# A change to a kernel

A Trainium2 kernel in raw Bass. Each change is traced through the code before it is run; then its result is given, and at the end why.

## The inputs

From the reference program:

~~~python
D_MODEL = 2048
BATCH = 1
SEQ = 256
DEPTH = 1
HEAD_DIM = 128
SB_HEADS = 8
DSA_HEADS = 8
IDX_HEADS = 16
IDX_DIM = 64
TOPK_MAX = 256
D_FF = 5632
CONV_WIDTH = 3
Q_BLOCK = 128
ROPE_THETA = 10000.0
NORM_EPS = 1e-6
N_MOD = 6
SB_WIDTH = SB_HEADS * HEAD_DIM
DSA_WIDTH = DSA_HEADS * HEAD_DIM
IDX_Q_WIDTH = IDX_HEADS * IDX_DIM
IN_SPLIT_SIZES = (SB_WIDTH, SB_WIDTH, SB_WIDTH, DSA_WIDTH, DSA_WIDTH, DSA_WIDTH,
                  IDX_Q_WIDTH, IDX_DIM, IDX_HEADS, D_MODEL, D_MODEL)
IN_WIDTH = 3 * SB_WIDTH + 3 * DSA_WIDTH + IDX_Q_WIDTH + IDX_DIM + IDX_HEADS + 2 * D_MODEL
N_META = 16
CONV_W = D_MODEL // 2
N_CONV_GROUPS = 16
CONV_K = 3
RWKV_W = D_MODEL // 2
HEAD_N = 64
N_RWKV_HEADS = RWKV_W // HEAD_N
DECAY_LORA = 96
AAA_LORA = 96
GATE_LORA = 256
FFN_K = 3
RMS_EPS = 1e-6
GN_EPS = 64e-5
DECAY_SCALE = math.exp(-0.5)
CONV_COLS = 3 * CONV_W
RWKV_COLS = 3 * RWKV_W + DECAY_LORA + AAA_LORA + GATE_LORA
IN_COLS = CONV_COLS + RWKV_COLS
def setup_inputs(seed=0):
    out = dict(first_inputs(seed))
    for name, value in second_inputs(seed + 1).items():
        if name != "x":
            out[name + "_2"] = value
    return out
def setup_inputs(seed=0):
    import zlib
    import numpy as np
    out = dict(_drawn_inputs(seed))
    spreads = {}
    factors = {'conv_b': 4.674,
     'w_decay_up_2': 8.0,
     'a_up_2': 3.4,
     'k_k_2': 8.0,
     'ln_x_w_2': 2.995,
     'ln_x_b_2': 7.735}
    for name, (base, spread) in spreads.items():
        noise = np.random.default_rng([zlib.crc32(name.encode()), seed]).standard_normal(out[name].shape)
        drawn = base * np.exp(spread * noise) if base else spread * noise
        out[name] = jnp.asarray(drawn.astype(out[name].dtype))
    for name, factor in factors.items():
        out[name] = (out[name] * factor).astype(out[name].dtype)
    return out
~~~

## The kernel

This version passes the check below. Parts that the changes do not touch are left out, as marked.

~~~python
import math
from contextlib import ExitStack
import numpy as np
import concourse.bass as bass
from concourse import mybir
F32 = mybir.dt.float32
F32R = mybir.dt.float32r
I32 = mybir.dt.int32
ACT = mybir.ActivationFunctionType
ALU = mybir.AluOpType
AX = mybir.AxisListType.X
P = 128
D = 2048
WORK = 18432
KD = D // P
T = 256
META = 16
# ... lines 18 to 26 left out
SLOT = KH * UNIT
NSLOT = 4
LATE = 512
NLATE = 4 * D // LATE
# ... lines 31 to 46 left out
KW = W // P
# ... lines 48 to 64 left out
CONSTS = [("ident", P), ("tri", P), ("heads", P), ("past", 384), ("seen", 384), ("invf", 2), ("sign", 2),
          ("strict", L), ("incl", L), ("first", L)] + [(f"level{b}", L) for b in LEVELS]
STREAM = [("ada", 1, 32, 4, 1), ("sb", 4, 6, 3, 1), ("ki", 1, 2, 2, 3), ("qi", 1, 8, 4, 1), ("dsa", 4, 6, 3, 1),
          ("merge", 8, 6, 3, 1), ("wo", 4, 4, 4, 1), ("up", 11, 8, 4, 1), ("down", 11, 4, 4, 1),
          ("conv2", 4, 6, 3, 1), ("rkv", 3, 8, 4, 1), ("lora", 1, 4, 4, 2),
          ("mix2", 2, 8, 4, 1), ("up2", 11, 8, 4, 1), ("down2", 11, 4, 4, 1)]
PLAN = {p[0]: p for p in STREAM}
# ... lines 72 to 79 left out
    count, before = [0] * NSLOT, {}
    for name, iters, units, slots, dmas in STREAM:
        before[name] = list(count)
# ... lines 83 to 86 left out
    count, before = 0, {}
# ... lines 88 to 94 left out
def first(i):
    return isinstance(i, int) and i == 0
class Steps:
    def __init__(self, eng, sem):
        self.eng, self.sem, self.base, self.i, self.per, self.n = eng, sem, 0, 0, 0, 0
    def begin(self, i, per=None):
        if first(i) or (per is not None and self.per == 0):
            self.base, self.n = self.base + self.n, 0
        if first(i) and per is None:
            self.i, self.per = 0, 0
        else:
            self.i, self.per = i, self.n if per is None else per
        self.n = 0
    def end(self):
        assert self.per == 0 or self.n == self.per, (self.n, self.per)
    def leave(self, count):
        self.base, self.i, self.per, self.n = self.base + count * self.per, 0, 0, 0
    def mark(self, ins):
        self.n += 1
        ins.then_inc(self.sem, 1)
    def wait(self):
        self.eng.wait_ge(self.sem, self.base + self.i * self.per + self.n)
# ... lines 117 to 131 left out
def build(nc, A, out):
    before, unit0 = landed_before(), units_before()
    with ExitStack() as ctx:
# ... lines 135 to 141 left out
        def sem(name):
            return ctx.enter_context(nc.semaphore(name))
        bank = ctx.enter_context(nc.psum_tensor("bank", [P, 8, 512], F32))
        ring = sb("ring", [P, NSLOT, SLOT])
        whi_at = cursor[0]
        whi = sb("whi", [P, 2, SLOT], F32R)
        wlo = sb("wlo", [P, 2, SLOT], F32R)
# ... lines 149 to 155 left out
        fT = sb("fT", [P, KD, NT], at=hhi_at)
# ... lines 157 to 170 left out
        late_ring = sb("late_ring", [P, NSLOT, LATE], at=xhi_at)
# ... lines 172 to 186 left out
        def const(name):
            lo, hi = cw[name]
            return consts[:, lo:hi]
# ... lines 190 to 201 left out
            return views
        def tile(t, i):
            return t[:, i, :] if isinstance(i, int) else t[:, bass.ds(i, 1), :].rearrange("p a n -> p (a n)")
        def weights(slot, k, n):
            return ring[:, slot, 0:k * n].rearrange("p (k n) -> p k n", k=k)
        def parts(u, k, n):
            return tuple(w[:, u % 2, 0:k * n].rearrange("p (k n) -> p k n", k=k) for w in (whi, wlo))
        params_in, consts_in, pos_in = sem("params_in"), sem("consts_in"), sem("pos_in")
        x_loaded = sem("x_loaded")
        landed = [sem(f"landed{s}") for s in range(NSLOT)]
        hi_done, lo_done, used = sem("hi_done"), sem("lo_done"), sem("used")
        x_hi, x_lo = sem("x_hi"), sem("x_lo")
        tile_done = sem("tile_done")
        h_scaled, h_hi, h_lo = sem("h_scaled"), sem("h_hi"), sem("h_lo")
        y_hi, y_lo = sem("y_hi"), sem("y_lo")
        ada_used, ada_summed = sem("ada_used"), sem("ada_summed")
        late_landed = [sem(f"late_landed{n}") for n in range(NSLOT)]
        late_used, late_summed = sem("late_used"), sem("late_summed")
        lora_landed, gate_landed = sem("lora_landed"), sem("gate_landed")
        phase_done = sem("phase_done")
        act_step, dve_step, pool_step = sem("act_step"), sem("dve_step"), sem("pool_step")
        ones_set = sem("ones_set")
        stored = sem("stored")
        squared, summed, rooted, normed, shifted = (sem(n) for n in ("squared", "summed", "rooted", "normed", "shifted"))
        z_done, s_done, o_done, zm_done, sp_done, l_done, d_done, w_done = (
            sem(n) for n in ("z_done", "s_done", "o_done", "zm_done", "sp_done", "l_done", "d_done", "w_done"))
        q_read, k_read, v_read, q2_read, k2_read, v2_read = (
            sem(n) for n in ("q_read", "k_read", "v_read", "q2_read", "k2_read", "v2_read"))
        angle_done, sines, dots_done, relu_done, relu_used = (
# ... lines 231 to 236 stand in the diff
        meta_loaded = sem("meta_loaded")
        b_copied, x_read = sem("b_copied"), sem("x_read")
        c_copied, own_done, lora_ready, tap2_done, silu2_done = (
            sem(n) for n in ("c_copied", "own_done", "lora_ready", "tap2_done", "silu2_done"))
        kk_squared, kk_summed, kk_floored, kk_rooted = (sem(n) for n in ("kk_squared", "kk_summed", "kk_floored", "kk_rooted"))
        cum_done, exps_done, feat_done, n_raw, g0_done, t0_raw, t0_ready, nm_ready, w1_raw, w1_ready, tg_raw, tg_ready = (
            sem(n) for n in ("cum_done", "exps_done", "feat_done", "n_raw", "g0_done", "t0_raw", "t0_ready", "nm_ready",
                             "w1_raw", "w1_ready", "tg_raw", "tg_ready"))
        task_done, tok_read, mat_read, x_raw, x_ready, u_raw, u_ready, h_raw, h_ready, y_raw, pair_done = (
            sem(n) for n in ("task_done", "tok_read", "mat_read", "x_raw", "x_ready", "u_raw", "u_ready", "h_raw", "h_ready",
                             "y_raw", "pair_done"))
        mean_raw, centred, y_squared, var_raw, var_read, gate_tiles = (
            sem(n) for n in ("mean_raw", "centred", "y_squared", "var_raw", "var_read", "gate_tiles"))
        loraup_tiles, loraup_evac = sem("loraup_tiles"), sem("loraup_evac")
        evac = {n: sem(f"{n}_evac") for n, *_ in STREAM}
        def arrived(eng, phase, u, i):
            _, _, units, slots, dmas = PLAN[phase]
            n = 16 * dmas
            eng.wait_ge(landed[u % slots], before[phase][u % slots] + n * (u // slots + 1) + i * (n * (units // slots)))
        def multiplied(eng, phase, u, i):
            eng.wait_ge(used, twice(phase, u, i) + 2)
        def twice(phase, u, i):
            return i * (2 * PLAN[phase][2]) + 2 * (unit0[phase] + u)
        def half_of(t, u, h, n):
            return t[:, u % 2, h * SLOT // 2:(h * SLOT + n) // 2]
        def round_unit(phase, u, i, n=SLOT):
            arrived(nc.scalar, phase, u, i)
            for h in range(2):
                if unit0[phase] or u >= 2 or not isinstance(i, int) or i:
                    nc.scalar.wait_ge(used, twice(phase, u, i) + (h - 3))
                nc.scalar.activation(half_of(whi, u, h, n), ring[:, u % PLAN[phase][3], h * n // 2:(h + 1) * n // 2], ACT.Copy)\
                    .then_inc(hi_done, 1)
        def rest_unit(phase, u, i, n=SLOT):
            for h in range(2):
                nc.vector.wait_ge(hi_done, twice(phase, u, i) + (h + 1))
                nc.vector.tensor_tensor(half_of(wlo, u, h, n), ring[:, u % PLAN[phase][3], h * n // 2:(h + 1) * n // 2],
                                        half_of(whi, u, h, n).bitcast(F32), ALU.subtract).then_inc(lo_done, 1)
        def is_split(pe, phase, u, h, i):
            pe.wait_ge(lo_done, twice(phase, u, i) + (h + 1))
        KI_N = KH * 144
        def ahead(split, phase, i, last):
            for u in range(2):
                if last:
                    if phase in AFTER:
# ... lines 281 to 286 stand in the diff
            xunit0[name] = n_x
            n_x += PLAN[name][1] * PLAN[name][2]
        def x_number(phase, u, i):
            return i * PLAN[phase][2] + (xunit0[phase] + u)
        def x_buf(t, u, n):
            return t[:, u % 2, 0:n]
        def round_x(phase, u, i, srcs):
            if isinstance(i, int) and i == 0 and u < 2:
                pass
            else:
                nc.scalar.wait_ge(used, twice(phase, u, i) - 2)
            at = 0
            for src in srcs:
                n = src.shape[-1]
                last = nc.scalar.activation(xhi[:, u % 2, at:at + n], src, ACT.Copy)
                at += n
            last.then_inc(x_hi, 1)
        def rest_x(phase, u, i, srcs):
            nc.vector.wait_ge(x_hi, x_number(phase, u, i) + 1)
            at = 0
            for src in srcs:
                n = src.shape[-1]
                last = nc.vector.tensor_tensor(xlo[:, u % 2, at:at + n], src, xhi[:, u % 2, at:at + n].bitcast(F32), ALU.subtract)
                at += n
            last.then_inc(x_lo, 1)
        def threefold(out_ap, a, b, start, stop):
            kw = dict(skip_group_check=True)
            nc.tensor.matmul(out_ap, a[0], b[0], start=start, stop=False, **kw)
            nc.tensor.matmul(out_ap, a[0], b[1], start=False, stop=False, **kw)
            return nc.tensor.matmul(out_ap, a[1], b[0], start=False, stop=stop, **kw)
# ... lines 317 to 335 left out
        late_acc = work[:, WORK - LATE:WORK]
        acc = work[:, 0:2 * D].rearrange("p (b n) -> p b n", b=2)
        past, seen = const("past"), const("seen")
        gates_at = 2 * 8 * T + KD * T + 2 * KD * T
        gates = work[:, gates_at:gates_at + 4 * T].rearrange("p (a t) -> p a t", a=4)
        assert gates_at + 4 * T <= WORK - LATE
# ... lines 342 to 350 left out
        temp8, temp8b = fT[:, 0:KW, :], fT[:, KW:KD, :]
        def pair_tiles(par):
            t = (fT, other)[par]
# ... lines 354 to 357 left out
        hflat = fT[:].rearrange("p k t -> p (k t)")
# ... lines 359 to 364 left out
        TOLD = {name: n * KD for n, name in enumerate(("wo", "down", "g_final", "mixed", "down2", "result"))}
# ... lines 366 to 371 left out
        def _(sp):
# ... lines 373 to 377 left out
            def phase(name, units):
                _, count, per, slots, _ = PLAN[name]
                def read(u, i):
                    return (ada_used, i * per + (u + 1)) if name == "ada" else (lo_done, twice(name, u, i) + 2)
                def body(i):
                    for u in range(per):
                        if first(i) and u < slots:
# ... lines 385 to 391 left out
                for s in range(slots):
                    free[s] = read(per - slots + s, count - 1)
# ... lines 394 to 398 left out
            def halves_of(name, w, col0, step):
                slots = PLAN[name][3]
# ... lines 401 to 427 left out
            phase("wo", row_units(A["w_o"]))
# ... lines 429 to 431 left out
            phase("down", row_units(A["w_down"]))
# ... lines 433 to 452 left out
            phase("down2", row_units(A["w_down_2"]))
            for q in range(4):
                k = slice(q * KD // 4, (q + 1) * KD // 4)
                sp.wait_ge(tile_done, TOLD["result"] + k.stop)
# ... lines 457 to 488 left out
        def scaled(dst, src, g, n):
            def apply(k):
                nc.vector.scalar_tensor_tensor(dst[:, k, :], src[:, k, :], g[:, k:k + 1], rms[:, 0:n], ALU.mult, ALU.mult)\
                    .then_inc(tile_done, 1)
            return apply
        handed = {"act": 0, "dve": 0}
        def hand_act(n, shift=None):
            m = handed["act"]
            handed["act"] += 1
            for k in range(KD):
                nc.scalar.wait_ge(h_scaled, KD * m + k + 1)
                if shift is None:
                    ins = nc.scalar.activation(hhi[:, k, 0:n], hT[:, k, 0:n], ACT.Copy)
# ... lines 502 to 524 left out
        x1 = res[:, :, META:NT]
        h1 = (hhi[:, :, 0:T], hlo[:, :, 0:T])
        @block.tensor
        def _(pe):
# ... lines 529 to 534 left out
            for b in range(2):
                pe.wait_ge(ada_used, (b + 1) * KD)
                for m in range(KD):
                    last = nc.tensor.matmul(bank[:, 1, b * KD + m:b * KD + m + 1], acc[:, b, m * P:(m + 1) * P],
                                            ones[:, 0:1], start=True, stop=True)
                last.then_inc(ada_summed, 1)
            def late_sum(b):
                pe.wait_ge(late_used, b * KD + KD)
                for m in range(LATE // P):
                    col = b * (LATE // P) + (LATE_AT + m)
# ... lines 545 to 552 left out
            def project(phase, n, i, token_major, dst):
                for quarter in range(4):
                    half = quarter // 2
                    if first(i) and n == 0 and phase == "sb":
# ... lines 557 to 559 left out
                    for t in range(2):
                        tt = slice(t * P, (t + 1) * P)
                        for k in halves(quarter):
# ... lines 563 to 567 left out
                            last = threefold(bank[:, dst, t * T:(t + 1) * T], a, b, kk_ == 0 and t == 0,
# ... lines 569 to 574 left out
            def sb(i, head=True, tail=True):
                if head:
                    if not first(i):
# ... lines 578 to 587 left out
                if not first(i):
# ... lines 589 to 591 left out
                if tail:
                    for e in range(2):
                        pe.wait_ge(sp_done, i * 2 + (e - 1))
                        sp_ = s_e[:, e, :]
                        nc.tensor.matmul(bank[:, 6 + e, 0:T], const("tri"), sp_[:, 0:T], start=True, stop=False)
                        nc.tensor.matmul(bank[:, 6 + e, P:T], ones[:], sp_[:, T:384], start=False, stop=True)
                        nc.tensor.matmul(bank[:, 6 + e, T:384], const("tri"), sp_[:, T:384], start=True, stop=True)\
                            .then_inc(s_done, 1)
                if head:
                    if not first(i):
# ... lines 602 to 615 left out
            for quarter in range(4):
                half = quarter // 2
                is_split(pe, "ki", half, quarter % 2, 0)
                w = [half_of(x, half, quarter % 2, KI_N).rearrange("p (k n) -> p k n", k=KH // 2) for x in (whi, wlo)]
                tiles_in = [(k, quarter * (KH // 2) + k) for k in range(KH // 2)]
                for k, kk_ in tiles_in:
                    threefold(bank[:, 6, 0:T], [x[:, k, 0:P] for x in w], [x[:, kk_, :] for x in h1], kk_ == 0, kk_ == KD - 1)
                for t in range(2):
                    for k, kk_ in tiles_in:
                        last = threefold(bank[:, 7, t * IDX_HEADS:(t + 1) * IDX_HEADS],
# ... lines 626 to 628 left out
            def pair_of_tiles(phase, s, i, rhs, width, free):
                for quarter in range(4):
                    half = quarter // 2
                    if first(i) and s == 0 and phase in ("up", "conv2", "up2"):
# ... lines 633 to 635 left out
                    for t in range(2):
# ... lines 637 to 639 left out
                        for k in halves(quarter):
                            last = threefold(bank[:, q, 0:width], [x[:, k, t * P:(t + 1) * P] for x in w],
# ... lines 642 to 658 left out
            def dsa(i, head=True, tail=True):
                if head:
                    if not first(i):
# ... lines 662 to 671 left out
                if not first(i):
# ... lines 673 to 675 left out
                if tail:
                    for e in range(2):
                        pe.wait_ge(probs_done, i * 2 + (e - 1))
                        for n in range(3):
                            last = nc.tensor.transpose(bank[:, 6 + e, n * P:(n + 1) * P], s_c[:, e, n * P:(n + 1) * P],
                                                       const("ident"))
                        last.then_inc(turned, 1)
                if head:
                    if not first(i):
# ... lines 685 to 694 left out
            def merge(i):
                def free(q):
                    if not first(i):
                        pe.wait_ge(merge_read[q // 2], i * 2 + (q % 2 - 1))
                for s in range(2):
                    for h in range(2):
                        is_split(pe, "merge", s, h, i)
                        w = parts(s, KW, UNIT)
                        for t in range(2):
                            if h == 0:
                                free(2 * s + t)
                            for k in halves(h):
                                last = threefold(bank[:, 2 * s + t, 0:T], [x[:, k, t * P:(t + 1) * P] for x in w],
                                                 [x[:, s * KW + k, :] for x in (yhi, ylo)], k == 0, k == KW - 1)
                        last.then_inc(used, 1)
                if not first(i):
                    pe.wait_ge(merge_read[3], i * 2)
                    late_sum(i + 7)
                for s in (2, 3):
                    for quarter in range(4):
# ... lines 715 to 717 left out
                        for t in range(2):
                            if quarter == 0:
                                free(2 * s + t)
                            for k in halves(quarter):
                                last = threefold(bank[:, 2 * s + t, 0:T], [x[:, k, t * P:(t + 1) * P] for x in w],
                                                 [x[:, half * KH + k, :] for x in h1], half == 0 and k == 0,
                                                 half == 1 and k == KH - 1)
                        last.then_inc(used, 1)
            repeat(pe, 8, merge)
            pe.wait_ge(merge_read[3], 16)
            late_sum(NLATE - 1)
            phase_end(pe, 6)
            def linear(phase, src, free=None):
                _, count, per, _, _ = PLAN[phase]
                def body(i):
                    def bank_free(q):
                        if not first(i):
                            if free:
                                free(i, q)
                            else:
                                pe.wait_ge(evac[phase], i * per + (q + 1 - per))
                    for s in range(per // 2):
                        pair_of_tiles(phase, s, i, *src(s), bank_free)
                repeat(pe, count, body)
            def by_rows(phase):
                _, count, per, _, _ = PLAN[phase]
                def body(i):
                    for u in range(per):
                        pe.wait_ge(x_lo, x_number(phase, u, i) + 1)
# ... lines 747 to 758 stand in the diff
            phase_end(pe, 8, meet=False)
            handed_on[0] += 1
            linear("up", lambda s: (h1, T))
            phase_end(pe, 9)
            by_rows("down")
            phase_end(pe, 10, meet=False)
            norm_pe(pe, T, free=(tile_done, TOLD["down"] + 2))
            phase_end(pe, 11, meet=False)
            norm_pe(pe, NT)
            phase_end(pe, 12, meet=False)
            handed_on[0] += 1
            hboth = (hhi, hlo)
            linear("conv2", lambda s: (hboth, NT), free=lambda i, q: pe.wait_ge((b_copied, c_copied, x_read)[q // 2], i * 2 + (q % 2 - 1)))
            phase_end(pe, 13)
            linear("rkv", lambda s: (hboth, NT))
            phase_end(pe, 14)
            linear("lora", lambda s: (hboth, NT))
            pe.wait_ge(lora_landed, 32)
            pe.wait_ge(lora_ready, 2)
            for u in range(2):
                for j in range(KW):
                    if u == 0:
                        if j == 0:
                            pe.wait_ge(evac["lora"], 4)
                    else:
                        pe.wait_ge(loraup_evac, j + 1)
                    nc.tensor.matmul(bank[:, j, 0:NT], ring[0:LORA, 2, u * W + j * P:u * W + (j + 1) * P],
                                     wdad[0:LORA, u, :], start=True, stop=True).then_inc(loraup_tiles, 1)
            for j in range(KW):
                pe.wait_ge(kk_squared, 1)
                pe.wait_ge(loraup_evac, KW + j + 1)
                nc.tensor.matmul(bank[:, j, 0:NT], const("heads"), temp8[:, j, :], start=True, stop=True).then_inc(kk_summed, 1)
# ... lines 791 to 796 left out
            def recur(i, par):
                cum, cumc, cpm, Ep, Em, Epm, k2, bb, kt, bt, rkr, vt, AR, ecm, mids = pair_tiles(par)
                rows = [slice(0, RN), slice(RN, P)]
                def task(n):
# ... lines 801 to 805 left out
                    if n < 3:
                        src = (kt, bt, vt)[n]
                        for c in range(NC):
                            last = nc.tensor.transpose(bank[0:L, b, c * P:(c + 1) * P], chunk(src, c), const("ident"))
# ... lines 810 to 815 left out
                    else:
                        last = nc.tensor.matmul(bank[:, b, 0:NT], const("heads"), rkr, start=True, stop=True)
# ... lines 818 to 825 left out
                for e in range(2):
                    pe.wait_ge(g0_done, i * 2 + (e + 1))
                    for c in range(NC):
                        last = nc.tensor.transpose(bank[0:L, 2 + e, c * L:(c + 1) * L], G[0:L, e, c * L:(c + 1) * L],
                                                   const("ident")[0:L, 0:L])
# ... lines 831 to 896 left out
            for j in range(KW):
                nc.tensor.matmul(bank[:, j, 0:NT], const("heads"), zr[:, j, :], start=True, stop=True).then_inc(mean_raw, 1)
            for j in range(KW):
                pe.wait_ge(y_squared, j + 1)
                nc.tensor.matmul(bank[:, j, 0:NT], const("heads"), kk[:, j, :], start=True, stop=True).then_inc(var_raw, 1)
# ... lines 902 to 907 left out
            def mix(i):
                for u in range(8):
                    pe.wait_ge(x_lo, x_number("mix2", u, i) + 1)
                    w = parts(u, 2, W)
                    for k in range(2):
                        is_split(pe, "mix2", u, k, i)
                        for m in range(KW):
                            if not first(i) and u == 0 and k == 0:
                                pe.wait_ge(evac["mix2"], i * KW + (m + 1 - KW))
                            last = threefold(bank[:, m, 0:NT], [x[:, k, m * P:(m + 1) * P] for x in w],
# ... lines 918 to 930 left out
            by_rows("down2")
            phase_end(pe, 22, meet=False)
            norm_pe(pe, T, free=(tile_done, TOLD["down2"] + 2))
            phase_end(pe, 23)
        @block.scalar
        def _(act):
# ... lines 937 to 941 left out
            norm_act(act, x1, T, step)
# ... lines 943 to 950 left out
            def overlapped(body, count, per):
                body(0, tail=False)
                with act.Fori(1, count - 1) as i:
                    step.begin(i - 1, per)
                    body(i)
                    step.end()
                step.begin(count - 2, per)
# ... lines 958 to 961 left out
            def attended(i, o_sem, yT):
                act.wait_ge(o_sem, i * 2)
                for e in range(2):
                    if e == 0:
                        nc.scalar.activation(tile(yT, i * 2 - 2), bank[:, 3, 0:T], ACT.Copy)
                    else:
                        nc.scalar.activation(tile(yT, i * 2 - 1), bank[:, 3, T:2 * T], ACT.Copy)
# ... lines 969 to 1002 left out
            def dsa(i, head=True, tail=True, last=False):
# ... lines 1004 to 1016 left out
                if tail:
                    for e in range(2):
                        act.wait_ge(turned, i * 2 + (e - 1))
                        nc.scalar.activation(s_f[:, e, :], bank[:, 6 + e, 0:384], ACT.Copy).then_inc(turned_read, 1)
# ... lines 1021 to 1024 left out
            overlapped(dsa, 4, 0)
            phase_end(act, 5)
            nc.scalar.activation(yhi[:], work[:, 0:KD * T].rearrange("p (k t) -> p k t", k=KD), ACT.Copy).then_inc(y_hi, 1)
            def merge(i, last):
                for u in range(2, 6):
                    round_unit("merge", u, i)
                if not first(i):
                    act.wait_ge(merged, i * 2)
                for s in (2, 3):
                    if s == 3:
                        ahead(round_unit, "merge", i, last)
                    multiplied(act, "merge", 2 * s - 1, i)
                    for t in range(2):
                        nc.scalar.activation(gates[:, 2 * s + t - 4, :], bank[:, 2 * s + t, 0:T], ACT.Sigmoid)\
                            .then_inc(merge_read[s], 1)
            rotated(act, 8, merge)
            phase_end(act, 6)
            def by_rows_act(phase, src):
                _, count, per, _, _ = PLAN[phase]
                def body(i, last):
                    if first(i):
                        for u in range(2):
                            round_x(phase, u, i, src(u, i))
                    for u in range(2, per):
                        round_x(phase, u, i, src(u, i))
                        round_unit(phase, u, i)
                    for u in range(2):
                        if not last:
                            round_x(phase, u, i + 1, src(u, i + 1))
                            round_unit(phase, u, i + 1)
# ... lines 1055 to 1060 stand in the diff
            hand_act(T, mod[:, 3, :])
            phase_end(act, 8)
            def linear_act(phase, read):
                _, count, per, _, _ = PLAN[phase]
                def body(i, last):
                    for s in range(per // 2):
                        if s < per // 2 - 1:
                            round_unit(phase, 2 * s + 2, i)
                            round_unit(phase, 2 * s + 3, i)
                        elif phase != "lora":
                            ahead(round_unit, phase, i, last)
                        read(s, i)
                rotated(act, count, body)
            def up(s, i):
                if s == 0 and not first(i):
                    act.wait_ge(acted, i * 4)
                multiplied(act, "up", 2 * s + 1, i)
                for t in range(2):
                    q = 2 * s + t
                    f = 4 * i + (2 * (s // 2) + t + (KF if s % 2 else 0))
                    nc.scalar.activation(cv[:, q, 0:T], bank[:, q, 0:T], ACT.Identity, scale=pcol("conv_w", 4 * KF + f),
                                         bias=pcol("conv_b", f)).then_inc(tap_done, 1)
                if s % 2:
                    for t in range(2):
                        act.wait_ge(evac["up"], i * 8 + (2 * s - 2 + t + 1))
                        nc.scalar.activation(sa[:, s - 1 + t, :], cv[:, 2 * s - 2 + t, 0:T], ACT.Silu).then_inc(silu_done, 1)
            linear_act("up", up)
            phase_end(act, 9)
            by_rows_act("down", lambda u, i: [tile(actT, i * 4 + u)])
            phase_end(act, 10, meet=False)
            norm_act(act, x1, T, step, ready=(tile_done, TOLD["down"]))
# ... lines 1092 to 1094 left out
            norm_act(act, res, NT, step, ready=(tile_done, TOLD["g_final"]))
            hand_act(NT)
            phase_end(act, 12)
            def conv2(s, i):
                if s < 2:
                    if s == 0 and not first(i):
                        act.wait_ge(evac["conv2"], i * 2)
                    multiplied(act, "conv2", 2 * s + 1, i)
                    for t in range(2):
                        nc.scalar.activation((bs, cs)[s][:, t, :], bank[:, 2 * s + t, 0:NT], ACT.Copy)\
# ... lines 1105 to 1107 left out
            def rkv(s, i):
                multiplied(act, "rkv", 2 * s + 1, i)
                for t in range(2):
# ... lines 1111 to 1113 left out
                    nc.scalar.activation(tile(zr, f), bank[:, q, 0:NT], ACT.Copy, scale=m).then_inc(own_done, 1)
# ... lines 1115 to 1119 left out
            def lora(s, i):
                multiplied(act, "lora", 2 * s + 1, i)
                for dst, src, m in lora_parts[2 * s:2 * s + 2]:
                    nc.scalar.activation(dst, src, ACT.Copy, scale=m).then_inc(own_done, 1)
# ... lines 1124 to 1135 left out
            def decays(i, par):
# ... lines 1137 to 1142 left out
                nc.scalar.activation(vt, tile(zr, i + 2 * KW), ACT.Copy).then_inc(exps_done, 1)
            def recur(i, par, last):
                nl = len(LEVELS)
                for e in range(2):
                    act.wait_ge(t0_raw, i * 2 + (e + 1))
                    nc.scalar.activation(TT[0:L, e, :], bank[0:L, 2 + e, 0:NT], ACT.Copy).then_inc(t0_ready, 1)
                for l in range(nl):
                    for e in range(2):
                        n = 2 * l + e
                        act.wait_ge(w1_raw, i * 2 * nl + (n + 1))
                        nc.scalar.activation(W1[0:L, e, :], bank[0:L, e, 0:NT], ACT.Copy).then_inc(w1_ready, 1)
                        if n < 3:
                            act.wait_ge(task_done, i * 10 + (n + 1))
                            dst = (tokK, tokB, tokV)[n]
                            nc.scalar.activation(dst[0:L, :, :].rearrange("p a t -> p (a t)"), bank[0:L, 6 + n % 2, :], ACT.Copy)\
# ... lines 1158 to 1160 left out
                for c in range(NC):
                    act.wait_ge(x_raw, i * NC + (c + 1))
                    nc.scalar.activation(Xs[0:L, :].rearrange("p (a v) -> p a v", a=2), bank[0:L, 0:2, 0:RN], ACT.Copy).then_inc(x_ready, 1)
                act.wait_ge(y_raw, i + 1)
                y = tile(zr, i)
                nc.scalar.activation(y[0:RN, :], bank[0:RN, 4, 0:NT], ACT.Copy)
                nc.scalar.activation(y[RN:P, :], bank[RN:P, 5, 0:NT], ACT.Copy).then_inc(pair_done, 1)
# ... lines 1168 to 1181 left out
            def mix(i, last):
                def src(u):
                    return [yconv[:, k, :] if k < KW else zr[:, k - KW, :] for k in (2 * u, 2 * u + 1)]
                if first(i):
# ... lines 1186 to 1198 left out
            norm_act(act, fT, NT, step, ready=(evac["mix2"], 0))
            phase_end(act, 19, meet=False)
            norm_act(act, res, NT, step, ready=(tile_done, TOLD["mixed"]))
            hand_act(NT)
            phase_end(act, 20)
            def up2(s, i):
                if s == 0 and not first(i):
                    act.wait_ge(evac["up2"], i * 8)
                if s % 2 == 0:
                    multiplied(act, "up2", 2 * s + 1, i)
                    for t in range(2):
                        nc.scalar.activation(cv[:, 2 * s + t, 0:T], bank[:, 2 * s + t, HALO:T + HALO], ACT.Copy,
# ... lines 1211 to 1217 left out
            by_rows_act("down2", lambda u, i: [tile(actT, i * 4 + u)])
            phase_end(act, 22, meet=False)
            norm_act(act, fT[:, :, 0:T], T, step, ready=(tile_done, TOLD["down2"]))
            phase_end(act, 23)
        @block.vector
        def _(dve):
# ... lines 1224 to 1236 left out
            for n in range(4):
# ... lines 1238 to 1241 left out
                step(nc.vector.tensor_scalar(angles[:, 0, :], posf, const("invf")[:, f:f + 1], None, ALU.mult))
# ... lines 1243 to 1251 left out
            for b in range(2):
                for k in range(KD):
                    u = b * KD + k
                    arrived(dve, "ada", u, 0)
                    if k == 0:
                        ins = nc.vector.tensor_scalar(acc[:, b, :], ring[:, u % NSLOT, :], cact[:, k:k + 1], None, ALU.mult)
                    else:
                        dve.wait_ge(ada_used, u)
                        ins = nc.vector.scalar_tensor_tensor(acc[:, b, :], ring[:, u % NSLOT, :], cact[:, k:k + 1],
                                                             acc[:, b, :], ALU.mult, ALU.add)
# ... lines 1262 to 1268 left out
            norm_dve_handing(dve, x1, gain[:, 0, :], T, step, mod[:, 0, :])
            dve.wait_ge(sines, 4)
            step(nc.vector.tensor_scalar(tabs128[:, 0, 0:T], tabs128[:, 0, 0:T], const("sign")[:, 0:1], None, ALU.mult))
            nc.vector.tensor_scalar(tabs64[:, 0, :], tabs64[:, 0, :], const("sign")[:, 1:2], None, ALU.mult)
# ... lines 1273 to 1275 left out
            def late(b, j0, j1):
                for j in range(j0, j1):
# ... lines 1278 to 1280 left out
                    if j == 0:
                        if not first(b):
# ... lines 1283 to 1288 left out
            def overlapped(body, count, per):
                body(0, tail=False)
                with dve.Fori(1, count - 1) as i:
                    step.begin(i - 1, per)
                    body(i)
                    step.end()
                step.begin(count - 2, per)
# ... lines 1296 to 1299 left out
            def sb(i, head=True, tail=True, last=False):
# ... lines 1301 to 1308 left out
                if head:
                    multiplied(dve, "sb", 1, i)
# ... lines 1311 to 1319 left out
                if head:
                    late(i, 3, 6)
                    rest_unit("sb", 5, i)
                    multiplied(dve, "sb", 3, i)
# ... lines 1324 to 1330 left out
                if head:
                    late(i, 6, KD if last else 11)
                    ahead(rest_unit, "sb", i, last)
                    multiplied(dve, "sb", 5, i)
# ... lines 1335 to 1353 left out
            multiplied(dve, "ki", 1, 0)
            rope(kiT, bank[:, 6, 0:T], T, tabs64, 32, evac["ki"], 1)
            nc.vector.tensor_copy(small[:, 0:2 * IDX_HEADS], bank[:, 7, 0:2 * IDX_HEADS]).then_inc(evac["ki"], 1)
            for q in range(8):
# ... lines 1358 to 1362 left out
                multiplied(dve, "qi", q // 2 * 2 + 1, 0)
# ... lines 1364 to 1390 left out
            def dsa(i, head=True, tail=True, last=False):
# ... lines 1392 to 1401 left out
                if head:
                    multiplied(dve, "dsa", 1, i)
# ... lines 1404 to 1412 left out
                if head:
                    late(i + 4, 0, 6)
                    rest_unit("dsa", 5, i)
                    multiplied(dve, "dsa", 3, i)
# ... lines 1417 to 1419 left out
                    multiplied(dve, "dsa", 5, i)
# ... lines 1421 to 1437 left out
                    for t in range(2):
                        dve.wait_ge(merge_read[2 + s], i * 2 + (t + 1))
                        nc.vector.tensor_tensor(gates[:, 2 * s + t, :], gates[:, 2 * s + t, :],
                                                bank[:, 2 * s + t, 0:T], ALU.mult).then_inc(merge_read[s], 1)
                for t in range(2):
                    dve.wait_ge(merge_read[1], i * 2 + (t + 1))
                    nc.vector.tensor_tensor(tile(mergedT, i * 2 + t), gates[:, t, :], gates[:, 2 + t, :],
                                            ALU.add).then_inc(merged, 1)
            rotated(dve, 8, merge)
            dve.wait_ge(late_summed, NLATE)
            step(nc.vector.tensor_tensor(flat[:, 2 * KD:6 * KD], bank[:, 7, LATE_AT:LATE_AT + 4 * KD],
                                         param("b_ada", 2 * KD, 6 * KD), ALU.add))
            nc.vector.scalar_tensor_tensor(gain[:, 1, :], mod[:, 4, :], 1.0, param("g_ffn"), ALU.add, ALU.mult)
            nc.vector.tensor_scalar(mod[:, 2, :], mod[:, 2, :], 1.0, None, ALU.add)
            step(nc.vector.tensor_scalar(mod[:, 5, :], mod[:, 5, :], 1.0, None, ALU.add))
            phase_end(dve, 6)
            def by_rows_dve(phase, src):
                _, count, per, _, _ = PLAN[phase]
                def body(i, last):
                    if first(i):
                        for u in range(2):
                            rest_x(phase, u, i, src(u, i))
                    for u in range(2, per):
                        rest_x(phase, u, i, src(u, i))
                        rest_unit(phase, u, i)
                    for u in range(2):
                        if not last:
                            rest_x(phase, u, i + 1, src(u, i + 1))
                            rest_unit(phase, u, i + 1)
                    if last:
# ... lines 1468 to 1476 stand in the diff
            phase_end(dve, 7)
            norm_dve_handing(dve, x1, gain[:, 1, :], T, step, mod[:, 3, :])
            phase_end(dve, 8)
            def linear_dve(phase, read, per_steps=None):
                _, count, per, _, _ = PLAN[phase]
                def body(i, last):
                    step.begin(i)
                    for s in range(per // 2):
                        if s < per // 2 - 1:
                            rest_unit(phase, 2 * s + 2, i)
                            rest_unit(phase, 2 * s + 3, i)
                        elif phase != "lora":
                            ahead(rest_unit, phase, i, last)
                        read(s, i)
                    step.end()
                rotated(dve, count, body)
                step.leave(count)
            def up(s, i):
                for t in range(2):
                    q = 2 * s + t
                    f = 4 * i + (2 * (s // 2) + t + (KF if s % 2 else 0))
                    dve.wait_ge(tap_done, i * 8 + (q + 1))
                    c, b = cv[:, q, 0:T], bank[:, q, 0:T]
                    step(nc.vector.scalar_tensor_tensor(c[:, 1:T], b[:, 0:T - 1], pcol("conv_w", 2 * KF + f), c[:, 1:T],
                                                        ALU.mult, ALU.add))
                    nc.vector.scalar_tensor_tensor(c[:, 2:T], b[:, 0:T - 2], pcol("conv_w", f), c[:, 2:T],
                                                   ALU.mult, ALU.add).then_inc(evac["up"], 1)
                if s % 2:
                    for t in range(2):
                        dve.wait_ge(silu_done, i * 4 + (s - 1 + t + 1))
# ... lines 1507 to 1511 left out
            by_rows_dve("down", lambda u, i: [tile(actT, i * 4 + u)])
            add_gated("down", mod[:, 5, :])
            phase_end(dve, 10)
            norm_dve(dve, T, step, scaled(x1, x1, param("g_final"), T))
# ... lines 1516 to 1522 left out
            def conv2(s, i):
                if s < 2:
                    return
                multiplied(dve, "conv2", 5, i)
# ... lines 1527 to 1572 left out
            def mask(name):
                return const(name)[0:L, :].unsqueeze(1).to_broadcast([L, NC, L])
# ... lines 1575 to 1600 left out
            def recur(i, par, last_pair):
# ... lines 1602 to 1604 left out
                if not first(i):
                    dve.wait_ge(pair_done, i)
                for e in range(2):
# ... lines 1608 to 1610 left out
                    step(nc.vector.tensor_tensor(by_chunk(G[0:L, e, :]), by_chunk(N[0:L, e, :]), mask("first"), ALU.mult))
                    nc.vector.tensor_tensor(by_chunk(G[0:L, e, :]), by_chunk(G[0:L, e, :]),
                                            const("ident")[0:L, 0:L].unsqueeze(1).to_broadcast([L, NC, L]), ALU.add)\
# ... lines 1614 to 1685 left out
            def mix(i, last):
                def src(u):
                    return [yconv[:, k, :] if k < KW else zr[:, k - KW, :] for k in (2 * u, 2 * u + 1)]
                if first(i):
# ... lines 1690 to 1699 left out
                multiplied(dve, "mix2", 7, i)
                for m in range(KW):
                    nc.vector.tensor_copy(tile(fT, i * KW + m), bank[:, m, 0:NT]).then_inc(evac["mix2"], 1)
                if not last:
                    rest_x("mix2", 1, i + 1, src(1))
                    rest_unit("mix2", 1, i + 1)
            rotated(dve, 2, mix)
            phase_end(dve, 18)
            def add_normed(g, n, dst):
                def apply(k):
                    step(nc.vector.scalar_tensor_tensor(fT[:, k, 0:n], fT[:, k, 0:n], param(g, k), rms[:, 0:n], ALU.mult, ALU.mult))
                    nc.vector.tensor_tensor(dst[:, k, :], dst[:, k, :], fT[:, k, 0:n], ALU.add).then_inc(tile_done, 1)
                return apply
            norm_dve(dve, NT, step, add_normed("g_post_mix", NT, res))
            phase_end(dve, 19)
            norm_dve_handing(dve, res, param("g_pre_ffn"), NT, step)
            phase_end(dve, 20)
            def up2(s, i):
                for t in range(2):
                    if s % 2 == 0:
                        q = 2 * s + t
                        f = 4 * i + (s + t)
                        dve.wait_ge(tap2_done, i * 4 + (s + t + 1))
                        step(nc.vector.scalar_tensor_tensor(cv[:, q, 0:T], bank[:, q, 1:T + 1], pcol("conv_ffn", f + KF),
                                                            cv[:, q, 0:T], ALU.mult, ALU.add))
                        nc.vector.scalar_tensor_tensor(cv[:, q, 0:T], bank[:, q, 0:T], pcol("conv_ffn", f),
                                                       cv[:, q, 0:T], ALU.mult, ALU.add).then_inc(evac["up2"], 1)
                    else:
                        q = 2 * s + t
                        if t == 0:
                            multiplied(dve, "up2", 2 * s + 1, i)
                        dve.wait_ge(silu2_done, i * 4 + (s - 1 + t + 1))
                        nc.vector.tensor_tensor(tile(actT, i * 4 + (s - 1 + t)), sa[:, s - 1 + t, :],
                                                bank[:, q, 0:T], ALU.mult).then_inc(evac["up2"], 1)
# ... lines 1734 to 1742 stand in the diff
        @block.gpsimd
        def _(pool):
            pool.wait_ge(phase_done, 3 * 2)
            def late_loads(b):
                for j in range(KD):
                    if not first(b) or j >= NSLOT:
                        pool.wait_ge(late_used, b * KD + (j + 1 - NSLOT))
                    v = feature_major(A["w_ada"])[:, j:j + 1, :]
                    v = v[:, :, 2 * D:2 * D + LATE] if isinstance(b, int) else v[:, :, bass.ds(b * LATE + 2 * D, LATE)]
                    nc.gpsimd.dma_start(late_ring[:, j % NSLOT:j % NSLOT + 1, :], v).then_inc(late_landed[j % NSLOT], 16)
            repeat(pool, NLATE, late_loads)
            pool.wait_ge(consts_in, 16)
            def recur(i):
                nl = len(LEVELS)
                for l, b in enumerate(LEVELS):
                    for e in range(2):
                        if l == 0:
                            pool.wait_ge(g0_done, i * 2 + (e + 1))
                        if l >= 2:
                            pool.wait_ge(w1_raw, i * 2 * nl + (2 * (l - 2) + e + 1))
                        nc.gpsimd.tensor_tensor(
                            NM[0:L, l % 2, e * NT:(e + 1) * NT].rearrange("p (c t) -> p c t", c=NC),
                            N[0:L, e, :].rearrange("p (c t) -> p c t", c=NC),
                            const(f"level{b}")[0:L, :].unsqueeze(1).to_broadcast([L, NC, L]), ALU.mult).then_inc(nm_ready, 1)
            repeat(pool, KW, recur)
def constant_block():
    where, width = offsets(CONSTS)
    c = np.zeros((P, width), np.float32)
    def put(name, a):
        lo = where[name][0]
# ... lines 1773 to 1775 left out
    put("ident", (p == j).astype(np.float32))
# ... lines 1777 to 1795 left out
    put("first", level(1))
# ... lines 1797 to 1837 left out
~~~

## The check

Each version is built for the chip and then run in the instruction-level simulator with its race detector on. The run must end, and the outputs must be finite and agree with the reference within bounds. A version can fail by a data race, a semaphore race, a deadlock, NaN or inf, wrong values, a read of memory that it has not written, or a refusal by the build. The simulator fills memory that was never written with NaN and refuses most reads of bytes that still belong to an earlier tile.

## Change 1, to the kernel above

~~~diff
--- before.py
+++ after.py
@@ -231,6 +231,7 @@
             sem(n) for n in ("angle_done", "sines", "dots_done", "relu_done", "relu_used"))
         logits_done, max_done, exp_done, probs_done, turned, turned_read, o2_done = (
             sem(n) for n in ("logits_done", "max_done", "exp_done", "probs_done", "turned", "turned_read", "o2_done"))
+        rows_copied, rows_turned = sem("rows_copied"), sem("rows_turned")
         merge_read = [sem(f"merge_read{s}") for s in range(4)]
         merged, tap_done, silu_done, acted = sem("merged"), sem("tap_done"), sem("silu_done"), sem("acted")
         cact_ready = sem("cact_ready")
@@ -281,6 +282,9 @@
                         split(AFTER[phase], u, 0, *((KI_N,) if AFTER[phase] == "ki" else ()))
                 else:
                     split(phase, u, i + 1)
+        ROWS = ("wo", "down", "down2")
+        def turned_tile(f):
+            return bank[:, 4 * (f // 2 % 2) + f // 4, (f % 2) * T:(f % 2 + 1) * T]
         X_PHASES = ("wo", "down", "mix2", "down2")
         xunit0, n_x = {}, 0
         for name in X_PHASES:
@@ -747,12 +751,20 @@
                         b = [x_buf(x, u, T) for x in (xhi, xlo)]
                         for h in range(2):
                             is_split(pe, phase, u, h, i)
-                            for m in range(h * KW, (h + 1) * KW):
-                                last = threefold(bank[:, m // 2, (m % 2) * T:(m % 2 + 1) * T],
-                                                 [x[:, u % 2, m * P:(m + 1) * P] for x in (whi, wlo)], b,
-                                                 first(i) and u == 0 and m % 2 == 0, False)
+                            for t in range(2):
+                                for j in (2 * h, 2 * h + 1):
+                                    last = threefold(bank[:, 4 * t + j, :], [x[:, t * P:(t + 1) * P] for x in b],
+                                                     [x[:, u % 2, j * LATE:(j + 1) * LATE] for x in (whi, wlo)],
+                                                     first(i) and u == 0, False)
                             last.then_inc(used, 1)
                 repeat(pe, count, body)
+                n = ROWS.index(phase)
+                for f in range(KD):
+                    if f % 4 == 0:
+                        pe.wait_ge(rows_copied, n * 8 + 2 * (f // 4 + 1))
+                    for t in range(2):
+                        last = nc.tensor.transpose(turned_tile(f)[:, t * P:(t + 1) * P], acc[:, t, f * P:(f + 1) * P], const("ident"))
+                    last.then_inc(rows_turned, 1)
             by_rows("wo")
             phase_end(pe, 7, meet=False)
             norm_pe(pe, T, free=(tile_done, TOLD["wo"] + 2))
@@ -1055,6 +1067,11 @@
                     if last:
                         ahead(round_unit, phase, i, True)
                 rotated(act, count, body)
+                multiplied(act, phase, per - 1, count - 1)
+                for j in range(4):
+                    for t in range(2):
+                        nc.scalar.activation(acc[:, t, j * LATE:(j + 1) * LATE], bank[:, 4 * t + j, :], ACT.Copy)\
+                            .then_inc(rows_copied, 1)
             by_rows_act("wo", lambda u, i: [tile(mergedT, i * 4 + u)])
             phase_end(act, 7, meet=False)
             norm_act(act, x1, T, step, ready=(tile_done, TOLD["wo"]))
@@ -1468,9 +1485,9 @@
                         ahead(rest_unit, phase, i, True)
                 rotated(dve, count, body)
             def add_gated(phase, gate):
-                multiplied(dve, phase, PLAN[phase][2] - 1, PLAN[phase][1] - 1)
                 for f in range(KD):
-                    nc.vector.scalar_tensor_tensor(x1[:, f, :], bank[:, f // 2, (f % 2) * T:(f % 2 + 1) * T], gate[:, f:f + 1],
+                    dve.wait_ge(rows_turned, ROWS.index(phase) * KD + f + 1)
+                    nc.vector.scalar_tensor_tensor(x1[:, f, :], turned_tile(f), gate[:, f:f + 1],
                                                    x1[:, f, :], ALU.mult, ALU.add).then_inc(tile_done, 1)
             by_rows_dve("wo", lambda u, i: [tile(mergedT, i * 4 + u)])
             add_gated("wo", mod[:, 2, :])
@@ -1734,9 +1751,9 @@
             linear_dve("up2", up2)
             phase_end(dve, 21)
             by_rows_dve("down2", lambda u, i: [tile(actT, i * 4 + u)])
-            multiplied(dve, "down2", 3, PLAN["down2"][1] - 1)
             for f in range(KD):
-                nc.vector.tensor_copy(fT[:, f, 0:T], bank[:, f // 2, (f % 2) * T:(f % 2 + 1) * T]).then_inc(tile_done, 1)
+                dve.wait_ge(rows_turned, ROWS.index("down2") * KD + f + 1)
+                nc.vector.tensor_copy(fT[:, f, 0:T], turned_tile(f)).then_inc(tile_done, 1)
             phase_end(dve, 22)
             norm_dve(dve, T, step, add_normed("g_post_ffn", T, x1))
             phase_end(dve, 23)
~~~

### Trace

1. The hunks in order.
 - Semaphores `rows_copied` and `rows_turned` are added.
 - `ROWS` and `turned_tile(f)` are added: bank `4*(f//2%2)+f//4`, half `f%2`.
 - `by_rows` (wo, down, down2) swaps its operands. The x slices become stationary and 512 weight columns become moving, with output in bank `4t+j`. After the loop it transposes `acc` back into banks with `turned_tile`.
 - `by_rows_act` copies the eight banks into `acc` after its loop, with 8 increments of `rows_copied`.
 - `add_gated` waits on `rows_turned` per feature tile and reads `turned_tile(f)`.
 - The down2 copy into `fT` gets the same wait and read.

2. Product shapes. Stationary `x[:, t*P:(t+1)*P]` is [128,128] and moving `[:, u%2, j*LATE:(j+1)*LATE]` is [128,512], so the output is 128 tokens by 512 features, exactly one 2 KiB bank. The three terms are b_hi·w_hi, b_hi·w_lo and b_lo·w_hi, the same set as before. For h=0, j=0,1 covers columns 0..1023. `half_of` with h=0 gives columns 0..SLOT/2, and 512·4=2048 columns make the full row, so `is_split` still covers each half.

3. Start flags. Is any partial sum cleared? At i=0, u=0 each bank `4t+j` gets one `start=True`: h=0 starts banks 0,1,4,5 and h=1 starts 2,3,6,7. The other terms and trips use start=False. Each bank holds one group, so no second start can clear a sum. That closes.

4. Are the banks free at phase start? h=0 now reaches banks 4 and 5 earlier than before. wo follows `phase_end(pe, 6)`, down follows `phase_end(pe, 9)` and down2 follows a linear phase ended by 21 on ACT and DVE. Those phase ends do not carry `meet=False`, so earlier readers are met. The body of `phase_end` is left out.

5. The ACT copies. `multiplied(act, phase, per - 1, count - 1)` waits for `twice+2`, the last increment of `used` by the phase. It is attached to the last matmul, and matmuls complete in program order, so all eight banks are final. Copies run j=0: banks 0,4; j=1: 1,5; j=2: 2,6; j=3: 3,7. PSUM is legal to read for ScalarE, and `acc` is F32 in SBUF.

6. Who else owns `acc` = `work[:, 0:4096]`? In the dsa tail `work[:, 0:KD*T]` is the attention result, already split into yhi/ylo before merge. For down and down2, `actT` may overlap it; its placement is left out. Any x read precedes the copies: PE waits `x_lo` for every u, DVE increments `x_lo` after reading src, and ACT rounded it before that. The last `used` covers all of these. `gates` start at 4096+4096+8192=16384, clear of 4096. No printed line shows a live value there.

7. PE waits. n=0: f=0 waits 2, f=4 waits 4, f=8 waits 6, f=12 waits 8. down waits 10,12,14,16 and down2 waits 18..24. ACT increments 8 per phase, so the last value is 24. At f=0, value 2 means banks 0 and 4 were copied. f=0..3 write banks 0,0,4,4 and f=4..7 write 1,1,5,5. f=15 writes 4·1+3=7, half 1. ACT meanwhile reads only banks of a later j, so PE and ACT never meet in a bank.

8. Transposed contents. `acc[:, t, f*P:(f+1)*P]` is tokens by features. The result lands features on partitions at columns `t*P` inside the half. Both t give 256 tokens, which matches `x1[:, f, :]`. fp32 data and the fp32 identity agree. The values are right.

9. DVE waits. `rows_turned` gains 1 per f, so DVE waits 1..16 for wo, 17..32 for down and 33..48 for down2. The counts match.

10. Does DVE share a bank with PE while reading? For f=0 PE writes bank 0 columns 0..255 and does `last.then_inc(rows_turned, 1)`. DVE passes `wait_ge(rows_turned, 1)` and reads `turned_tile(0)`: bank 0, columns 0..255, all 128 partitions. PE next has f=1: the `f % 4 == 0` guard is false, so there is no wait, and it writes bank 0, columns 256..511. Could anything hold PE until DVE is done? No `tile_done` wait stands in the loop; the first is in `norm_pe(..., free=(tile_done, TOLD["wo"] + 2))`, after all 16 tiles. Could the increment come only after f=1? No, it is attached to f=0's second transpose. So the read of tile 0 and the write of tile 1 are unordered.

11. Do disjoint columns save it? The Trainium skill's PSUM page says the collision goes by bank × 32-partition quadrant. It says a TensorE write against a VectorE read there is an error even at disjoint columns. Both accesses span all four quadrants. The same meeting occurs at f=2/3 in bank 4, at f=4/5 in bank 1, and on to f=14/15 in bank 7, in each of the three phases.

12. Was this so before? The former `add_gated` began with `multiplied(...)` on the last unit, so all PE writes were finished before DVE read, and down2 had the same wait. Both waits were removed. The norm's `+2` still waits for both tiles of bank 0 and remains sound, but it stands too late to help.

13. Deadlock check. ACT depends on PE's products, PE's transposes depend on ACT's copies, and DVE depends on the transposes. ACT's copies do not await DVE's adds, and the `ahead` work precedes the copies. No cycle appears.

14. Weighing. Products, layout, counts and the `acc` lifetime hold as printed. The fault is the per-tile handoff of two tiles that share one bank: PE writes the odd tile with no wait while DVE is released to read the even one. It should first appear in wo, at f=0 against f=1 in bank 0. The forecast is a race report for a PSUM bank conflict.

Verdict before the run: it fails with a data race (chance of passing: 10 in 100).

### Result

The version failed with a data race.

~~~text
PsumBankConflict: PSUM bank conflict (core 0): DVE READ(bank) and the earlier PE WRITE(bank) both use PSUM bank 0, partitions 0-31, and nothing orders them: the earlier instruction is PE instruction #5780 and engine DVE is only synchronized with PE instructions through #5778.
Prior Instruction I-4024 :  PE Matmult out=[dt.float32@bank_set+384:[[4096, 128], [1, 128]]] in=[dt.float32@consts_59_set:[[1768, 128], [1, 128]], dt.float32@work_72_set+2176:[[18432, 128], [1, 128]]] start_tensor_calc=True stop_tensor_calc=True is_transpose=True tile_size=(128, 128) tile_position=(0, 0)  update:S[rows_turned]++1
Current Instruction I-15814 : DVE TensorScalarPtr wait:S[rows_turned]>=1 out=[dt.float32@res_52_set+16:[[4352, 128], [1, 256]]] in=[dt.float32@bank_set:[[4096, 128], [1, 256]], dt.float32@mod_62_set+32:[[96, 128], [1, 1]], dt.float32@res_52_set+16:[[4352, 128], [1, 256]]] op0=AluOpType.mult reverse0=False op1=AluOpType.add reverse1=False apply_transpose=False is_tensor_scalar_addr=False is_scalar_tensor_tensor=True is_tensor_tensor_scan=False negate_second_output=False  update:S[tile_done]++1
~~~

## Trying a fix

Step 10 found this: PE #5780 writes `bank+384`, tile 1's second transpose, while DVE reads bank 0 on `rows_turned>=1`, synchronized only through #5778, tile 0's second transpose. Each DVE wait must cover both tiles of its bank; the down2 copy needs the same.

~~~diff
--- before.py
+++ after.py
@@ -1487,5 +1487,5 @@
             def add_gated(phase, gate):
                 for f in range(KD):
-                    dve.wait_ge(rows_turned, ROWS.index(phase) * KD + f + 1)
+                    dve.wait_ge(rows_turned, ROWS.index(phase) * KD + (f // 2 * 2 + 2))
                     nc.vector.scalar_tensor_tensor(x1[:, f, :], turned_tile(f), gate[:, f:f + 1],
                                                    x1[:, f, :], ALU.mult, ALU.add).then_inc(tile_done, 1)
@@ -1753,5 +1753,5 @@
             by_rows_dve("down2", lambda u, i: [tile(actT, i * 4 + u)])
             for f in range(KD):
-                dve.wait_ge(rows_turned, ROWS.index("down2") * KD + f + 1)
+                dve.wait_ge(rows_turned, ROWS.index("down2") * KD + (f // 2 * 2 + 2))
                 nc.vector.tensor_copy(fT[:, f, 0:T], turned_tile(f)).then_inc(tile_done, 1)
             phase_end(dve, 22)
~~~

DVE now waits 2, 2, 4, 4 up to 16, 16 for wo, and the same plus 16 or 32 later. Tiles 2m and 2m+1 fill one bank that PE does not write again before the norm, whose `+2` covers bank 0. The counts are reached without DVE, so no deadlock arises. The risk left is a hidden overlap of `acc` with buffers in left-out lines. Chance of passing: 85 in 100.

The patched version passed the check.

The pass confirms both waits, and with them the layout and counts, in the simulator; the patched version was not run on a chip. The patch cures the fault. It gives up the DVE read of an even tile before the odd tile's transposes, and keeps the handoff pair by pair. The forecast's "reached without DVE" is too wide: the products need DVE's `lo_done` and `x_lo`; what a phase's counts do not need is DVE's adds or copies of that same phase. The code shows no other place to mend.

## Why change 1 failed

The deciding rule is the one in the message and on the Trainium skill's PSUM page: a TensorE write and a VectorE read of one bank × quadrant need an order, whatever their columns. Before the change, the `multiplied(...)` waits held DVE until all PE products were finished.

By that page a run on a chip can go wrong when the accesses overlap: `PSUM_COLLISION`, status 1004 and wrong read data. Not run.

The trace in hindsight. Steps 10 and 11 decided it. The counts of steps 7 and 9 hold, and so does 16384 for the gates. Step 4 is unsupported in "ended by 21 on ACT and DVE": only `phase_end(dve, 21)` is printed, and an ACT one could stand only in left-out lines. Step 4 also rested on the left-out `phase_end` body, and step 6 on the unprinted placement of `actT`. The pass of the patched version settles both doubts for the simulator, along with the layout, the values and the absence of deadlock. No second fault showed.

To carry over. When a wait for a whole phase becomes a wait per tile, list which tiles share a PSUM bank. Each write of the other engine to that bank and quadrant must be ordered before the read or after it, whatever its columns. Here the reader's wait covers both tiles of the bank; a wait on PE for the read of the even tile would also give an order.
